# A change to a kernel

A Trainium2 kernel in Tile for eight cores. Each change is traced through the code before it is run; then its result is given, and at the end why.

## The inputs

From the reference program:

~~~python
D_MODEL = 2048
BATCH = 1
SEQ = 256
DEPTH = 1
DN_HEADS = 16
DN_DK = 128
DN_DV = 128
DN_CONV = 4
DN_CHUNK = 64
DN_QK = DN_HEADS * DN_DK
DN_V = DN_HEADS * DN_DV
DA_HEADS = 16
DA_HEAD_DIM = 64
DA_V_DIM = 2 * DA_HEAD_DIM
DA_QK = DA_HEADS * 2 * DA_HEAD_DIM
DA_V = DA_HEADS * DA_V_DIM
Q_BLOCK = 128
D_FF = -(-8 * D_MODEL // (3 * 256)) * 256
DEEPNORM_ALPHA = (2 * DEPTH) ** 0.25
DEEPNORM_BETA = (8 * DEPTH) ** -0.25
LN_EPS = 1e-5
RMS_EPS = 1e-6
IN_SIZES = (DN_QK, DN_QK, DN_V, DN_V, DN_HEADS, DN_HEADS, DA_QK, DA_QK, DA_V, D_MODEL, D_MODEL)
D_IN = sum(IN_SIZES)
kernel_name = 'hybrid_gdn_diffattn_alibi_deepnorm'
_drawn_inputs = setup_float32
def setup_float32(seed: int = 0) -> dict:
    key = jax.random.key(0)
    ks = jax.random.split(key, 16)
    f32 = jnp.float32
    bounds = _partition_bounds()
    def dense(k, shape, fan_in, gain=1.0):
        return jax.random.normal(k, shape, f32) * (gain * fan_in ** -0.5)
    col_scale = np.ones((D_IN,), np.float32)
    col_scale[bounds[2]:bounds[3]] = DEEPNORM_BETA
    col_scale[bounds[8]:bounds[9]] = DEEPNORM_BETA
    x = jax.random.normal(ks[0], (BATCH, SEQ, D_MODEL), f32)
    w_in = dense(ks[1], (DEPTH, D_MODEL, D_IN), D_MODEL) * jnp.asarray(col_scale)
    conv_w = dense(ks[2], (DEPTH, DN_CONV, 2 * DN_QK + DN_V), DN_CONV)
    a_log = jnp.log(jax.random.uniform(ks[3], (DEPTH, DN_HEADS), f32, 1.0, 16.0))
    dt = jnp.exp(jax.random.uniform(ks[4], (DEPTH, DN_HEADS), f32, math.log(1e-3), math.log(1e-1)))
    dt_bias = dt + jnp.log(-jnp.expm1(-dt))
    dn_norm_w = 1.0 + 0.02 * jax.random.normal(ks[5], (DEPTH, DN_DV), f32)
    da_lambda = 0.1 * jax.random.normal(ks[6], (DEPTH, 4, DA_HEAD_DIM), f32)
    da_norm_w = 1.0 + 0.02 * jax.random.normal(ks[7], (DEPTH, DA_V_DIM), f32)
    w_branch_a = dense(ks[8], (DEPTH, DN_V, D_MODEL), DN_V, DEEPNORM_BETA)
    w_branch_b = dense(ks[9], (DEPTH, DA_V, D_MODEL), DA_V, DEEPNORM_BETA)
    w_out = dense(ks[10], (DEPTH, D_MODEL, D_MODEL), D_MODEL, DEEPNORM_BETA)
    ln_g = 1.0 + 0.02 * jax.random.normal(ks[11], (DEPTH, 2, D_MODEL), f32)
    ln_b = 0.02 * jax.random.normal(ks[12], (DEPTH, 2, D_MODEL), f32)
    w_gate = dense(ks[13], (DEPTH, D_MODEL, D_FF), D_MODEL, DEEPNORM_BETA)
    w_up = dense(ks[14], (DEPTH, D_MODEL, D_FF), D_MODEL, DEEPNORM_BETA)
    w_down = dense(ks[15], (DEPTH, D_FF, D_MODEL), D_FF, DEEPNORM_BETA)
    return {'x': x, 'w_in': w_in, 'conv_w': conv_w, 'a_log': a_log, 'dt_bias': dt_bias,
            'dn_norm_w': dn_norm_w, 'da_lambda': da_lambda, 'da_norm_w': da_norm_w,
            'w_branch_a': w_branch_a, 'w_branch_b': w_branch_b, 'w_out': w_out,
            'ln_g': ln_g, 'ln_b': ln_b, 'w_gate': w_gate, 'w_up': w_up, 'w_down': w_down}
def setup_float32(seed=0):
    import zlib
    import numpy as np
    out = dict(_drawn_inputs(seed))
    spreads = {}
    factors = {'a_log': 3.048, 'dn_norm_w': 8.0, 'da_lambda': 3.354, 'da_norm_w': 8.0}
    for name, (base, spread) in spreads.items():
        noise = np.random.default_rng([zlib.crc32(name.encode()), seed]).standard_normal(out[name].shape)
        drawn = base * np.exp(spread * noise) if base else spread * noise
        out[name] = __import__('jax').numpy.asarray(drawn.astype(out[name].dtype))
    for name, factor in factors.items():
        out[name] = (out[name] * factor).astype(out[name].dtype)
    return out
def setup_inputs():
    return {k: jnp.asarray(v).astype(jnp.bfloat16) for k, v in setup_float32(0).items()}
~~~

## The kernel

This version passes the check below. Parts that the changes do not touch are left out, as marked.

~~~python
import ml_dtypes
import numpy as np
import concourse.bass as bass
from concourse import mybir
F32 = mybir.dt.float32
BF = mybir.dt.bfloat16
AF = mybir.ActivationFunctionType
OP = mybir.AluOpType
AX = mybir.AxisListType
ALPHA = 2.0 ** 0.25
RMS_EPS = 1e-6
LN_EPS = 1e-5
SQS = (128 * RMS_EPS * 2.0 ** 13) ** 0.5
SYNC = mybir.DependencyInfo(mybir.DependencyClass.Sync, mybir.DependencyReason.DATA)
ALL = ("core_a", "core_b", "hbm")
DQ, DK, DV, DZ, DB, DA_, AQ, AK, AV, GA, GB = (
    0, 2048, 4096, 6144, 8192, 8208, 8224, 10272, 12320, 14368, 16416)
def input_shard_spec():
    return {
        "a_log": (None, ALL),
        "dt_bias": (None, ALL),
        "w_branch_a": (None, None, ALL),
        "w_branch_b": (None, None, ALL),
        "w_out": (None, None, ALL),
        "w_gate": (None, None, ALL),
        "w_up": (None, None, ALL),
        "w_down": (None, None, ALL),
    }
def _consts():
# ... lines 30 to 46 left out
    off, parts, n = {}, [], 0
    for k, v in c.items():
        off[k] = (n, v.shape[1])
        parts.append(v.astype(np.float32))
# ... lines 51 to 60 left out
class Plan:
    def __init__(self):
        self.free = {"P": 0.0, "V": 0.0, "S": 0.0, "G": 0.0}
        self.ev, self.chains, self.cur, self.held = {}, [], None, {}
    def add(self, pri, gen, scope=None):
        self.chains.append({"pri": pri, "gen": gen, "t": 0.0, "last": None, "ev": [], "lock": None, "scope": scope})
    def op(self, eng, cost):
        c = self.cur
        if c is None:
            return
        start = max(self.free[eng], c["t"] + (0.2 if c["last"] not in (None, eng) else 0.0))
        self.free[eng] = c["t"] = start + cost
        c["last"] = eng
    def done(self, name, lag=0.0):
        self.ev[name] = (self.cur["t"] if self.cur else 0.0) + lag
    def side(self):
        return _Side(self)
    def release(self, name):
        self.held[name] -= 1
    def ready(self, c):
        if any(e not in self.ev for e in c["ev"]):
            return None
        if c["lock"] and self.held.get(c["lock"][0], 0) >= c["lock"][1]:
            return None
        t = c["t"] + (0.2 if c["last"] not in (None, "P") else 0.0)
        return max([t] + [self.ev[e] for e in c["ev"]])
    def run(self, hooks):
        while self.chains:
            for h in list(hooks):
                if not any(c["scope"] == h[0] for c in self.chains):
                    hooks.remove(h)
                    h[1]()
            now = self.free["P"]
            best = None
            for c in self.chains:
                r = self.ready(c)
                if r is None:
                    continue
                key = (0.0 if r <= now + 0.03 else r, c["pri"])
                if best is None or key < best[0]:
                    best = (key, c, r)
            if best is None:
                raise RuntimeError("no chain can go on: " + str([(c["pri"], c["ev"], c["lock"]) for c in self.chains]))
            c = best[1]
            self.free["P"] = max(now, best[2])
            c["t"] = max(c["t"], best[2])
            if c["lock"]:
                self.held[c["lock"][0]] = self.held.get(c["lock"][0], 0) + 1
            c["ev"], c["lock"], c["last"] = [], None, "P"
            self.cur = c
            try:
                y = next(c["gen"])
            except StopIteration:
                self.chains.remove(c)
                self.cur = None
                continue
            self.cur = None
            if isinstance(y, tuple):
                c["lock"] = y
            elif isinstance(y, list):
                c["ev"] = y
            elif isinstance(y, str):
                c["ev"] = [y]
class _Side:
    def __init__(self, plan):
        self.p = plan
    def __enter__(self):
        self.save = (self.p.cur["t"], self.p.cur["last"])
    def __exit__(self, *a):
        self.p.cur["t"], self.p.cur["last"] = self.save
class Eng:
    def __init__(self, real, key, plan):
        self._a = (real, key, plan)
    def __getattr__(self, name):
        real, key, plan = self._a
        fn = getattr(real, name)
        def call(*a, **k):
# ... lines 138 to 144 left out
            elif key == "V":
                aps = [x for x in list(a) + list(k.values()) if hasattr(x, "tensor")]
                fast = all(x.dtype == BF and x.tensor.name.split("_")[0] not in ("acc", "op", "dn") for x in aps)
                rate = 1.0
                if fast and name == "tensor_tensor":
                    rate = 2.0
                elif fast and name in ("tensor_scalar", "tensor_copy", "memset"):
                    rate = 4.0
                cost = (0.13 if name == "scalar_tensor_tensor" else 0.07) + n / 960.0 / rate
# ... lines 154 to 160 left out
def kernel(tc, ins, outs):
    nc = tc.nc
    plan = Plan()
    V, S, G, T = (Eng(e, k, plan) for e, k in ((nc.vector, "V"), (nc.scalar, "S"), (nc.gpsimd, "G"), (nc.tensor, "P")))
# ... lines 165 to 169 left out
    ET = mybir.EngineType
    with tc.sbuf_pool(name="sb", bufs=1) as sb, tc.psum_pool(name="ps", bufs=1) as pp:
        def t_(name, shape, dt=BF, tag=None, bufs=1):
            if tag is None:
                return sb.tile(shape, dt, name=name)
            return sb.tile(shape, dt, name=name, tag=tag, bufs=bufs)
        def d_(name, shape, dt=BF, tag=None, bufs=1):
            if tag is None:
                return dnp.tile(shape, dt, name=name)
            return dnp.tile(shape, dt, name=name, tag=tag, bufs=bufs)
        late = []
        def l_(name, shape, dt=BF, tag=None, bufs=1):
            if tag is None:
                return late[0].tile(shape, dt, name=name)
            return late[0].tile(shape, dt, name=name, tag=tag, bufs=bufs)
        cnt = [0]
        def ps(tag, shape, dt=F32):
            cnt[0] += 1
            return pp.tile(shape, dt, name=f"{tag}_{cnt[0]}", tag=tag, bufs={"acc": 2, "op": 2, "dn": 4}[tag])
# ... lines 189 to 194 left out
        hg = [[a[t][:].rearrange("p (r c) b -> p r c b", c=2) for a in (og[1], mg, hx)] for t in range(2)]
# ... lines 196 to 199 left out
        def ld(out, in_, us, name=None, eng=None, gap=0):
            d = (eng or nc.sync).dma_start(out=out, in_=in_)
            if gap and len(loads) >= gap:
                tc.add_manual_dep(d.ins, loads[-gap].ins.name, SYNC, reason="pace weight loads")
            loads.append(d)
            clock[0] += us
            if name:
                plan.ev[name] = clock[0] + 2.1
        cb = t_("cb", list(bfp.shape))
        C = {k: cb[:, o:o + n] for k, (o, n) in off.items()}
        dn_scope = tc.sbuf_pool(name="dnp", bufs=1)
        dnp = dn_scope.__enter__()
        xr = dnp.tile([128, 2, 2048], BF, name="xr", tag="x8", bufs=1)
# ... lines 213 to 215 left out
        wmid = {"k": wqkv[:, 0], "v": wqkv[:, 1], "q": wqkv[:, 2]}
        def ldx(j, eng):
            ld(xr[:, :, 512 * j:512 * j + 512], xv[:, :, 512 * j:512 * j + 512], 0.8, f"x{j}", eng)
        def ldk(j):
            ld(wmid["k"][:, 4 * j:4 * j + 4, :], win[:, 4 * j:4 * j + 4, wcol(DK)], 0.8, f"wk{j}")
# ... lines 221 to 225 left out
        wba = t_("wba", [128, 16, 32])
        ld(wba[:], win[:, :, DB:DB + 32], 0.9, "wba", nc.scalar)
        ald = t_("ald", [128, 4])
        nc.gpsimd.dma_start(out=ald[:, 0:2], in_=ins["a_log"][0, :].partition_broadcast(128))
        nc.gpsimd.dma_start(out=ald[:, 2:4], in_=ins["dt_bias"][0, :].partition_broadcast(128))
        pid = nc.sync.partition_id()
        def wcol(o):
            return bass.ds(pid * 256 + o, 256)
        cw4 = t_("cw4", [4, 3, 256])
        ld(cw4[:], ins["conv_w"][0].rearrange("j (s c) -> j s c", s=3)[:, :, bass.ds(pid * 256, 256)], 0.03, "cw4")
        for j in range(4):
            ldk(j)
# ... lines 238 to 249 left out
        for nm, o, q in (("k", DK, 4), ("v", DV, 4), ("aq", AQ, 4), ("ak", AK, 2), ("q", DQ, 4), ("z", DZ, 2), ("av", AV, 2), ("ga", GA, 2), ("gb", GB, 2)):
            for j in range(0 if nm == "k" else q):
                ks = slice(16 // q * j, 16 // q * (j + 1))
                ld(wmid[nm][:, ks, :], win[:, ks, wcol(o)], 3.18 / q, f"w{nm}{j}")
            if nm == "k":
                ld(cb[:, 128:], cb_d[:, 128:], 0.5, "cb")
            if nm == "aq":
                ld(cf[:], cf_d[:, :], 0.6)
                ld(slp[:], sl_d[bass.ds(pid, 1), :].partition_broadcast(128), 0.05, "cf")
                ld(nw[:, 0:1], ins["dn_norm_w"][0, :].unsqueeze(1), 0.05)
                ld(nw[:, 1:2], ins["da_norm_w"][0, :].unsqueeze(1), 0.05)
                ld(lmb[:], ins["da_lambda"][0].rearrange("a d -> d a"), 0.1)
                ld(lnr[0:16, :], ins["ln_g"][0, 0, :].rearrange("(k p) -> k p", p=128), 0.02)
                ld(lnr[16:32, :], ins["ln_b"][0, 0, :].rearrange("(k p) -> k p", p=128), 0.02, "small")
        for nm in ("w_branch_a", "w_branch_b", "w_out"):
            w = wmid[nm] = t_(nm, [128, 16, 256])
            v = ins[nm][0].rearrange("(k p) c -> p k c", p=128)
            for j in range(2):
                ks = slice(8 * j, 8 * j + 8)
                ld(w[:, ks, :], v[:, ks, :], 1.59, f"{nm}{j}", gap=3)
        with tc.collective(replica_groups=groups, shared_outs=shared, sems=20) as cc, \
                tc.manual_schedule(engines={ET.PE, ET.DVE, ET.Activation, ET.Pool}):
            sem = iter(cc.sems)
            trig = {}
            def gather(name, dst, src, pattern, how="repeat", us=3.4):
                s = next(sem)
                inc = cc.remote_dma_broadcast_einops(dst, src, remote_sem=s, **{how: pattern})
                cc.wait_inc(s, inc, acquire=[dst])
                trig[name] = cc.last_trigger
                plan.done("sent_" + name)
                plan.done(name, us)
            xT = t_("xT", [128, 16, 256])
            xown = t_("xown", [128, 2, 256], F32)
            U = [slice(0, 64), slice(64, 128)]
            ea = t_("ea", [128, 4], F32)
            w4 = d_("w4", [128, 16, 4])
            cw = d_("cw", [128, 6, 4])
            dg_ = d_("dgc", [128, 6, 4, 128])
            sil = d_("sil", [128, 6, 256])
            QKD = d_("QKD", [128, 4, 128])
            hbs = {nm: d_(f"hb{nm}", [128, 520], tag=f"hb{nm}")[:].rearrange("p (h c) -> p h c", h=2) for nm in "qkv"}
            for nm in "kvq":
                G.memset(hbs[nm][:, :, 0:4], 0.0)
            kt = d_("kt", [128, 4, 2, 128])
            aq = d_("aq", [128, 2, 2, 256])
            vn = d_("vn", [128, 4, 128])
            G.memset(QKD[:], 0.0)
            G.memset(kt[:], 0.0)
            G.memset(aq[:], 0.0)
            G.memset(vn[:], 0.0)
            S.activation(ea[:, 0:2], ald[:, 0:2], AF.Exp)
            S.activation(ea[:, 2:4], ea[:, 0:2], AF.Softplus)
            warm = d_("warm", [128, 512], tag="th", bufs=2)
            V.memset(warm[:], 0.0)
            wps_ = ps("dn", [128, 512])
            for _ in range(7):
                T.matmul(wps_[:], warm[:, 0:128], warm[:], start=True, stop=True)
            def setup():
                for j in range(4):
                    yield f"x{j}"
                    for kk in range(2):
                        p = ps("dn", [128, 2, 2, 128], BF)
                        for a in range(2):
                            k = 4 * j + 2 * kk + a
                            for t in range(2):
                                T.transpose(p[:, a, t, :], xr[:, t, 128 * k:128 * k + 128], C["ident"])
                        k = 4 * j + 2 * kk
                        with plan.side():
                            (V.tensor_copy if kk else S.copy)(xT[:, k:k + 2, :].rearrange("p a (t f) -> p a t f", t=2), p[:])
                            plan.done(f"xT{j}")
                plan.done("xT", 0.7)
            def convw():
                yield ["wba", "xT1"]
                V.tensor_copy(w4[:, :, 0:2], wba[:, :, bass.ds(pidv * 2, 2)])
                V.tensor_copy(w4[:, :, 2:4], wba[:, :, bass.ds(pidv * 2 + 16, 2)])
                plan.done("w4", 1.6)
                yield ["cw4", "xT1"]
                cwp = ps("dn", [128, 6, 4], BF)
                for s_ in range(3):
                    for h in range(2):
                        T.transpose(cwp[:, 2 * s_ + h, :], cw4[:, s_, 128 * h:128 * h + 128], C["ident"][0:4, 0:4])
                V.tensor_copy(cw[:], cwp[:])
                yield None
                for s_ in (1, 2, 0):
                    for h in range(2):
                        i_ = 2 * s_ + h
                        if s_ == 2 and h == 0:
                            yield "Rhl"
                        with plan.side():
                            (G if s_ == 0 else V).tensor_tensor(dg_[:, i_], C["ident"].unsqueeze(1).to_broadcast([128, 4, 128]), cw[:, i_, :].unsqueeze(2).to_broadcast([128, 4, 128]), OP.mult)
                            plan.free["V"] += 0.27 if s_ else 0.0
                            plan.done(f"dgc{s_}", 0.3)
                yield "silk"
                V.tensor_scalar(xown[:], xT[:, bass.ds(pidv * 2, 2), :], ALPHA, None, OP.mult)
            def block(nm, p, rows, evs, ts_=slice(0, 256)):
                w = wmid[nm]
                n = 0
                per = len(evs)
                for k0 in range(0, 16, 16 // per):
                    yield evs[k0 * per // 16]
                    for k in range(k0, k0 + 16 // per):
                        for h in range(2):
                            T.matmul(p[:, h, :], w[:, k, 128 * h:128 * h + 128], rows[:, k, ts_], start=(k == 0 and h == 0), stop=(k == 15), skip_group_check=True)
                            n += 1
                            if n % (4 if p.shape[2] == 128 else 2) == 0 and n < 32:
                                yield None
            def conv(s_, nm, pri):
                me = plan.cur
                yield [f"w{nm}0", "xT0"]
                yield ("acc", 2)
                acc = ps("acc", [128, 2, 256])
                yield from block(nm, acc, xT, [[f"w{nm}{j}", f"xT{j}"] for j in range(4)])
                hb = hbs[nm]
                with plan.side():
                    S.copy(hb[:, 0, 4:260], acc[:, 0, :])
                V.tensor_copy(hb[:, 1, 4:260], acc[:, 1, :])
                plan.release("acc")
                plan.done("main" + nm)
                me["pri"] = pri
                yield [f"dgc{s_}", "softplus"]
                cp_ = ps("dn", [128, 2, 256])
                for h in range(2):
                    for j in range(4):
                        T.matmul(cp_[:, h, :], dg_[:, 2 * s_ + h, j, :], hb[:, h, 1 + j:257 + j], start=(j == 0 and h == 0), stop=j == 3, skip_group_check=True)
                th = d_(f"th{s_}", [128, 2, 256], tag="th", bufs=2)
                S.activation(th[:], cp_[:], AF.Tanh, scale=0.5)
                V.scalar_tensor_tensor(sil[:, 2 * s_:2 * s_ + 2, :], th[:], 1.0, cp_[:], OP.add, OP.mult)
                plan.done("sil" + nm)
            phl = d_("phl", [128, 2, 4])
            nbeta = d_("nbeta", [128, 2, 2], F32)
            Rhl = d_("Rhl", [128, 2, 4, 64])
            Pc = d_("Pc", [128, 2, 4, 2])
            egs = d_("egs", [128, 16], F32)
            DTi = d_("DTi", [128, 4, 64])
            DTs = d_("DTs", [128, 4, 64])
            EGBs = []
            def decay():
                yield ["w4", "xT"]
                bap = ps("dn", [128, 2, 4])
                for t in range(2):
                    for k in range(16):
                        T.matmul(bap[:, t, :], xT[:, k, 128 * t:128 * t + 128], w4[:, k, :], start=(k == 0 and t == 0), stop=(k == 15), skip_group_check=True)
                za = d_("za", [128, 2, 2], F32)
                V.tensor_tensor(za[:], bap[:, :, 2:4], ald[:, 2:4].unsqueeze(1).to_broadcast([128, 2, 2]), OP.add)
                sp = d_("sp", [128, 2, 2], F32)
                S.activation(sp[:], za[:], AF.Softplus)
                plan.done("softplus")
                bt = d_("bt", [128, 2, 2], F32)
                with plan.side():
                    S.activation(bt[:], bap[:, :, 0:2], AF.Tanh, scale=0.5)
                    plan.free["S"] += 1.3
                V.tensor_tensor(sp[:], sp[:], ea[:, 0:2].unsqueeze(1).to_broadcast([128, 2, 2]), OP.mult)
                sp4 = sp[:].rearrange("p t h -> p (t h)")
                V.tensor_copy(phl[:, 0, :], sp4)
                V.tensor_tensor(phl[:, 1, :], sp4, phl[:, 0, :], OP.subtract)
                for i_ in range(2):
                    V.tensor_tensor(Rhl[:, i_], C["tri64"].unsqueeze(1).to_broadcast([128, 4, 64]), phl[:, i_, :].unsqueeze(2).to_broadcast([128, 4, 64]), OP.mult)
                plan.done("Rhl")
                for i_ in range(2):
                    G.tensor_tensor(Pc[:, i_], C["ch"].unsqueeze(1).to_broadcast([128, 4, 2]), phl[:, i_, :].unsqueeze(2).to_broadcast([128, 4, 2]), OP.mult)
                with plan.side():
                    V.tensor_scalar(nbeta[:], bt[:], -0.5, -0.5, OP.mult, OP.add)
                yield None
                dtp = ps("dn", [128, 4, 64])
                for u in range(2):
                    for i_ in range(2):
                        T.matmul(dtp[U[u]], C["sup"][U[u], U[u]], Rhl[U[u], i_], start=i_ == 0, stop=False, skip_group_check=True, tile_position=(64 * u, 64 * u))
                    T.matmul(dtp[U[u]], C["ident"][U[u], U[u]], C["big"][U[u]].unsqueeze(1).to_broadcast([64, 4, 64]), start=False, stop=True, skip_group_check=True, tile_position=(64 * u, 64 * u))
                S.activation(DTi[:], dtp[:], AF.Exp, scale=-1.0)
                V.tensor_tensor(DTs[:], DTi[:], C["id64"].unsqueeze(1).to_broadcast([128, 4, 64]), OP.subtract)
                plan.done("DTs")
                yield None
                gsp = ps("dn", [128, 16])
                for i_ in range(2):
                    T.matmul(gsp[:, 0:4], C["tri"], phl[:, i_, :], start=i_ == 0, stop=i_ == 1, skip_group_check=True)
                    T.matmul(gsp[:, 4:8], C["sup"], phl[:, i_, :], start=False, stop=i_ == 1, skip_group_check=True)
                    T.matmul(gsp[:, 8:16], C["ones"], Pc[:, i_].rearrange("p b c -> p (b c)"), start=False, stop=i_ == 1, skip_group_check=True)
                S.activation(egs[:], gsp[:], AF.Exp, scale=-1.0)
                plan.done("egs")
            def decayq():
                yield ["silq", "egs"]
                gbp = [ps("dn", [128, 4, 64]) for u in range(2)]
                for u in range(2):
                    for i_ in range(2):
                        T.matmul(gbp[u][:], C["ones"][U[u], :], Rhl[U[u], i_], start=i_ == 0, stop=i_ == 1, tile_position=(64 * u, 0))
                EGB = d_("EGB", [128, 520], tag="hbk")[:, 0:512].rearrange("p (u b c) -> p u b c", u=2, b=4)
                EGBs.append(EGB)
                for u in range(2):
                    S.activation(EGB[:, u], gbp[u][:], AF.Exp, scale=-1.0)
                plan.done("EGB")
            def kslice(h, n):
                return sil[:, 2 + h, 64 * n:64 * n + 64]
            def tile8(fn):
                for b in range(4):
                    for u in range(2):
                        fn(b, U[u], u)
            def prod(l_, r_):
                p = ps("dn", [128, 4, 64])
                tile8(lambda b, q, u: T.matmul(p[q, b, :], l_[q, b, :], r_[q, b, :], start=b == 0, stop=True, skip_group_check=True, tile_position=(64 * u, 64 * u)))
                return p
# ... lines 450 to 458 left out
            def delta():
# ... lines 460 to 463 left out
                ksp = ps("dn", [128, 4])
# ... lines 465 to 467 left out
                kkp = ps("dn", [128, 4, 64])
# ... lines 469 to 478 left out
                NT = d_("NT0", [128, 4, 64], tag="NT", bufs=2)
# ... lines 480 to 486 left out
                npp = ps("dn", [128, 4, 64], BF)
                tile8(lambda b, q, u: T.transpose(npp[q, b, :], NT[q, b, :], C["ident"][q, q], tile_position=(64 * u, 64 * u)))
                N = d_("N0", [128, 4, 64], tag="N", bufs=3)
                S.copy(N[:], npp[:])
                XT = d_("XT0", [128, 4, 64], tag="XT", bufs=2)
# ... lines 492 to 494 left out
                for lv in range(1, 7):
# ... lines 496 to 501 left out
                    if lv < 6:
                        N = d_(f"N{lv}", [128, 4, 64], tag="N", bufs=3)
                        with plan.side():
                            S.copy(N[:], n2[:])
                        if lv < 5:
                            NT = d_(f"NT{lv}", [128, 4, 64], tag="NT", bufs=2)
                            V.tensor_copy(NT[:], n2t[:])
                    if lv > 1:
# ... lines 510 to 515 left out
                        XT = XTn
                    yield None
                yield ["kg", "vt"]
                up = ps("dn", [128, 4, 128])
# ... lines 520 to 522 left out
                    wp = ps("dn", [128, 4, 64])
# ... lines 524 to 537 left out
                        wsp = ps("dn", [128, 2, 128])
# ... lines 539 to 546 left out
                        sp_ = ps("dn", [128, 2, 128])
# ... lines 548 to 558 left out
                kp = ps("dn", [128, 4, 128], BF)
# ... lines 560 to 572 left out
            def vtok():
                yield ["silv", "rk"]
                vp = ps("dn", [128, 4, 128], BF)
                for t in range(2):
                    for h in range(2):
                        T.transpose(vp[:, 2 * t + h, :], sil[:, 4 + h, 128 * t:128 * t + 128], C["ident"])
                for b in range(4):
                    S.activation(vt[:, b, :], vp[:, b, :], AF.Copy, scale=ks_[:, 2, b:b + 1])
                plan.done("vt")
# ... lines 582 to 587 left out
                qkp = ps("dn", [128, 4, 64])
# ... lines 589 to 661 left out
                lnp = ps("dn", [128, 32], BF)
# ... lines 663 to 666 left out
                lmp = ps("dn", [128, 2])
# ... lines 668 to 677 left out
                mp = ps("dn", [128, 2])
# ... lines 679 to 690 left out
                rp = ps("dn", [128, 2, 128])
# ... lines 692 to 714 left out
            def diff(t):
# ... lines 716 to 719 left out
                    def x8v(*shape):
                        n = int(np.prod(shape))
                        v = x8[:, pos[0]:pos[0] + n]
                        pos[0] += n
                        return v.rearrange("p (a b c) -> p a b c" if len(shape) == 3 else "p (a b) -> p a b", **dict(zip("abc", shape)))
# ... lines 725 to 728 left out
                W = 128 * (t + 1)
                rs = d_(f"rs{t}", [128, 2, 2], F32)
                nm_ = d_(f"nm{t}", [128, 2, 2], F32)
                for m in range(2):
                    sc = ps("dn", [128, 2, W])
                    for h in range(2):
                        T.matmul(sc[:, h, :], aq[:, m, h, 128 * t:128 * t + 128], ak[:, h, 0:W], start=h == 0, stop=True, skip_group_check=True)
                    V.tensor_tensor(sc[:], sc[:], bias[:, :, 256 - W:256], OP.add)
                    V.tensor_reduce(nm_[:, m, :], sc[:], AX.X, OP.max, negate=True)
                    with plan.side():
                        for h in range(2):
                            S.activation(ee[:, m, h, :], sc[:, h, :], AF.Exp, bias=nm_[:, m, h:h + 1], accum_out=rs[:, m, h:h + 1])
                    if m == 0:
                        yield None
                ri = d_(f"ri{t}", [128, 2, 2], F32)
                plan.cur["t"] += 0.7
                yield None
                V.reciprocal(ri[:], rs[:])
                V.tensor_scalar(ri[:, 1, :], ri[:, 1, :], nlam[:], None, OP.mult)
                for h in range(2):
                    V.tensor_scalar(ee[:, 1, h, :], ee[:, 1, h, :], ri[:, 1, h:h + 1], None, OP.mult)
                    V.scalar_tensor_tensor(pd[:, h, :], ee[:, 0, h, :], ri[:, 0, h:h + 1], ee[:, 1, h, :], OP.mult, OP.add)
                if t == 0:
                    plan.done("diff0")
                yield None
                ptp = ps("dn", [128, 2, t + 1, 128], BF)
# ... lines 755 to 761 left out
                for h in range(2):
                    for kt_ in range(t + 1):
                        T.matmul(op_[:, h, :], av[:, kt_, 128 * h:128 * h + 128], pT[:, h, kt_, :], start=(h == 0 and kt_ == 0), stop=kt_ == t, skip_group_check=True)
                yield from rms(op_, 1, t)
            x8t = []
            wAB = []
            def load_ab():
                yield "mainq"
                wA = sb.tile([128, 2, 16, 384], BF, name="wA", tag="W1", bufs=1)
                gv, uv = (ins[nm][0].rearrange("(k p) c -> p k c", p=128) for nm in ("w_gate", "w_up"))
                qs_ = [slice(4 * q, 4 * q + 4) for q in range(4)]
                for ks in qs_:
                    ld(wA[:, 0, ks, :], gv[:, ks, 0:384], 1.2, gap=3)
                    ld(wA[:, 1, ks, :], uv[:, ks, 0:384], 1.2, gap=3)
                yield "av"
                wB = sb.tile([128, 16, 640], BF, name="wB", tag="W2", bufs=1)
                for ks in qs_:
                    ld(wB[:, ks, 0:320], gv[:, ks, 384:704], 1.0, gap=2)
                    ld(wB[:, ks, 384:640], uv[:, ks, 384:640], 0.8, gap=2)
                for ks in (slice(0, 8), slice(8, 16)):
                    ld(wB[:, ks, 320:384], uv[:, ks, 640:704], 0.73, gap=2)
                wAB.extend((wA, wB))
                plan.done("wAB")
            def open_late():
                dn_scope.__exit__(None, None, None)
                scope = tc.sbuf_pool(name="late", bufs=1, reuse_waits="tile")
                late.append(scope.__enter__())
                late.append(scope)
                wd = l_("wd", [128, 6, 8, 256])
                late.append(wd)
                late.append(l_("lg", [128, 2048]))
                late.append(l_("lb", [128, 2048]))
                for t in range(2):
                    hT = l_(f"hT{t}", [128, 6, 128])
                    V.memset(hT[64:128, 5, :], 0.0)
                    hTs.append(hT)
                    xss.append(l_(f"xs{t}", [128, 2, 128]))
                    zb = l_(f"zb{t}", [128, 2, 134])
                    V.memset(zb[:], 0.0)
                    V.tensor_copy(zb[:, :, 128:130], lnco[:])
                    zbs.append(zb)
                V.tensor_scalar(lnca[:], lnco[:], 2.0 * ALPHA, None, OP.mult)
                plan.ev["late"] = max(plan.free.values())
            def load_wd():
                yield ["late", "sent_y0"]
                wd = late[2]
                first = len(loads)
                wv = ins["w_down"][0].rearrange("(r f) n -> r f n", r=8)
                for j in range(6):
                    n = 128 if j < 5 else 64
                    for r in (0, 4):
                        ld(wd[0:n, j, r:r + 4, :], wv[r:r + 4, 128 * j:128 * j + n, :].rearrange("r p n -> p r n"), 0.8, gap=2)
                for d in loads[first:first + 2]:
                    tc.add_manual_dep(d.ins, trig["y0"].ins.name, SYNC, reason="exchange first")
                for o in (0, 1024):
                    ld(late[3][:, o:o + 1024], ins["ln_g"][0, 1, o:o + 1024].partition_broadcast(128), 0.8, gap=2)
                    ld(late[4][:, o:o + 1024], ins["ln_b"][0, 1, o:o + 1024].partition_broadcast(128), 0.8, gap=2)
                plan.done("wd", 12.0)
            hTs, xss, zbs, ybs, bcs, pts = [], [], [], [], [], {}
            def merge(t):
                ts_ = slice(128 * t, 128 * t + 128)
                mm = [None, None]
                order = ((1, "w_branch_b", tgb, "gb"), (0, "w_branch_a", tga, "ga"))
                for br, nm, tg, gn in order:
                    yield [f"og{br}{t}", f"{gn}{t}_"]
                    yield ("acc", 2)
                    p = ps("acc", [128, 2, 128])
                    yield from block(nm, p, og[br][t], [f"{nm}0", f"{nm}1"], slice(0, 128))
                    m_ = t_(f"m{br}{t}", [128, 2, 128], F32, tag="mm", bufs=4)
                    V.scalar_tensor_tensor(m_[:], tg[:, :, ts_], 1.0, p[:], OP.add, OP.mult)
                    plan.release("acc")
                    mm[br] = m_
                mb = t_(f"mb{t}", [128, 2, 128], tag="mb", bufs=2)
                V.tensor_tensor(mb[:], mm[0][:], mm[1][:], OP.add)
                gather(f"mg{t}", mg[t][:], mb[:], "R p h f -> S p (R h) f")
                yield [f"mg{t}", "late"]
# ... lines 838 to 844 left out
                zb = zbs[t]
                V.scalar_tensor_tensor(yf[:], p[:], 0.5, xown[:, :, ts_], OP.mult, OP.add)
                plan.release("acc")
                with plan.side():
                    S.activation(zb[:, 0, 0:128], yf[:, 0, :], AF.Copy, scale=lnco[:, 0, 0:1])
                V.tensor_scalar(zb[:, 1, 0:128], yf[:, 1, :], lnco[:, 1, 0:1], None, OP.mult)
                with plan.side():
                    gather(f"z{t}", fy[t][:].rearrange("p (r f) -> p r f", r=8), zb[:].rearrange("p h f -> p (h f)"), "R p f -> S p R f")
                    trig[f"y{t}"] = cc.last_trigger
                    plan.done(f"sent_y{t}")
                with plan.side():
                    V.tensor_copy(yb[:], yf[:])
                S.activation(ysq[:], yf[:], AF.Square)
                yield None
                stp = ps("dn", [128, 2])
                for i_, src in enumerate((yb, ysq)):
                    for c in range(2):
                        T.matmul(stp[:, i_:i_ + 1], src[:, c, :], C["ones"][:, 0:1], start=(i_ == 0 and c == 0), stop=c == 1, skip_group_check=True)
                st = l_(f"st{t}", [128, 2], F32)
                V.tensor_scalar(st[:], stp[:], 1.0 / 2048, None, OP.mult)
                gather(f"y{t}", sg[t][:], st[:], "R p s -> S p R s", us=2.4)
            def ln1(t):
                yield f"y{t}"
                mv = l_(f"mv{t}", [128, 5], F32)
                V.tensor_reduce(mv[:, 0:2], sg[t][:].rearrange("p r s -> p s r"), AX.X, OP.add)
                dd = l_(f"dd{t}", [128, 2, 128])
                V.scalar_tensor_tensor(mv[:, 2:3], mv[:, 0:1], mv[:, 0:1], mv[:, 1:2], OP.mult, OP.subtract)
                V.tensor_scalar(mv[:, 2:3], mv[:, 2:3], -1.0, LN_EPS, OP.mult, OP.add)
                G.tensor_tensor(out=mv[:, 3:4], in0=mv[:, 2:3], in1=nhalf[:, 0:1], op=OP.pow)
                yield None
# ... lines 875 to 878 left out
                bp = ps("dn", [128, 2, 128])
# ... lines 880 to 886 left out
                G.tensor_tensor(xf[:], ybs[t][:], bc[:, 0:1, :].to_broadcast([128, 2, 128]), OP.mult)
                G.tensor_tensor(xf[:], xf[:], bc[:, 1:2, :].to_broadcast([128, 2, 128]), OP.add)
                for h in range(2):
                    G.tensor_scalar(xss[t][:, h, :], xf[:, h, :], lnca[:, h, 0:1], lnca[:, h, 1:2], OP.mult, OP.add)
                plan.done(f"xs{t}")
            def ffn(t):
# ... lines 893 to 895 left out
                for c in range(6):
# ... lines 897 to 900 left out
                    for i_ in range(1 if c == 5 else 2):
                        for k in range(16):
# ... lines 903 to 906 left out
                            else:
                                lw = wB[:, k, 256:384]
                            T.matmul(p[:, i_, :], lw, fy[t][:, 134 * k:134 * k + n_], start=(k == 0 and i_ == 0), stop=k == 15, skip_group_check=True)
                            if k % 4 == 3:
                                if k == 15 and (i_ or c == 5):
                                    plan.done(f"p{t}{c}")
                                yield None
            cgb = t_("cgb", [128, 6, 2, 2], F32)
            aabb = {}
            def act_a(t):
                for c in range(6):
# ... lines 918 to 924 left out
                    if t == 0:
                        V.tensor_copy(cgb[:, c, 0:nb, :], p[:, :, 128:130])
                    with plan.side():
                        for i_ in range(nb):
                            S.activation(aa[:, i_, :], bc[:, 1, :], AF.Identity, bias=cgb[:, c, i_, 1:2], scale=cgb[:, c, i_, 0:1])
                        plan.free["S"] += 0.22 * nb
                        plan.cur["t"] += 0.22 * nb
                        plan.done(f"a{t}{c}", 0.2)
                    V.tensor_tensor(bb[:, 0:nb, :], p[:, :, 0:128], bc[:, 0:1, :].to_broadcast([128, nb, 128]), OP.mult)
                    plan.done(f"b{t}{c}")
                    plan.release(("op", "acc")[c % 2])
            def act_b(t):
                for c in range(6):
                    yield [f"a{t}{c}", f"b{t}{c}"]
                    hT = hTs[t]
                    nb = 1 if c == 5 else 2
                    aa, bb = aabb[t, c]
                    V.tensor_tensor(bb[:, 0:nb, :], bb[:, 0:nb, :], aa[:, 0:nb, :], OP.add)
                    tt = l_(f"ft{t}{c}", [128, 128], tag="ft", bufs=2)
                    gg = l_(f"fgg{t}{c}", [128, 128], F32, tag="fgg", bufs=2)
                    q = slice(0, 64 if c == 5 else 128)
                    with plan.side():
                        if c == 5:
                            V.tensor_copy(bb[0:64, 1, :], bb[64:128, 0, :])
                    S.activation(tt[q], bb[q, 0, :], AF.Tanh, scale=0.5)
                    yield None
                    V.scalar_tensor_tensor(gg[q], tt[q], 1.0, bb[q, 0, :], OP.add, OP.mult)
                    V.tensor_tensor(hT[q, c, :], gg[q], bb[q, 1, :], OP.mult)
                    if c % 2:
                        gather(f"h{t}{c // 2}", hg[t][c // 2], hT[:, c - 1:c + 1, :], "R p c f -> S p R c f")
            def down(t):
                yield [f"h{t}0", "wd"]
                wd = late[2]
                p = ps("dn", [128, 256])
                for cp in range(3):
                    if cp == 2:
                        yield f"xs{t}"
                        for i_ in range(2):
                            T.matmul(p[:, 128 * i_:128 * i_ + 128], xss[t][:, i_, :], C["ident"], start=False, stop=False, skip_group_check=True)
                    yield f"h{t}{cp}"
                    for ci in range(2):
                        n = 64 if cp == 2 and ci else 128
                        for r in range(8):
                            T.matmul(p[:], hg[t][cp][0:n, r, ci, :], wd[0:n, 2 * cp + ci, r, :], start=(cp == 0 and ci == 0 and r == 0), stop=cp == 2, skip_group_check=True)
                            if r % 4 == 3 and not (ci and r == 7):
                                yield None
                b6 = l_(f"b6{t}", [128, 6], F32)
                with plan.side():
                    V.bn_stats(b6[:], p[:])
                    gather(f"bs{t}", bg[t][:], b6[:], "R p s -> S p R s", us=1.4)
                yo = l_(f"fyo{t}", [128, 256])
                S.copy(yo[:], p[:])
                gather(f"f{t}", fy[t][:, 0:2048].rearrange("p (r f) -> p r f", r=8), yo[:], "R p f -> S p R f", us=2.8)
            def final(t):
                yield f"bs{t}"
                mv = l_(f"fmv{t}", [128, 4], F32)
                V.bn_aggr(mv[:, 0:2], bg[t][:])
                V.tensor_scalar(mv[:, 1:2], mv[:, 1:2], 4 * LN_EPS, None, OP.add)
                G.tensor_tensor(out=mv[:, 2:3], in0=mv[:, 1:2], in1=nhalf[:, 0:1], op=OP.pow)
                V.scalar_tensor_tensor(mv[:, 3:4], mv[:, 0:1], -1.0, mv[:, 2:3], OP.mult, OP.mult)
                yield f"f{t}"
                us = [l_(f"fu{t}{q}", [128, 512], tag="fa" if q < 2 else "fb", bufs=3) for q in range(4)]
                def qs(a, q):
                    return a[:, 512 * q:512 * q + 512]
                def norm(q):
                    if q in (1, 2):
                        S.activation(us[q][:], qs(fy[t], q), AF.Identity, bias=mv[:, 3:4], scale=mv[:, 2:3])
                    else:
                        V.tensor_scalar(us[q][:], qs(fy[t], q), mv[:, 0:1], mv[:, 2:3], OP.subtract, OP.mult)
                def gain(q):
                    V.tensor_tensor(us[q][:], us[q][:], qs(late[3], q), OP.mult)
                def shift(q, eng=V, a=0, b=512):
                    eng.tensor_tensor(us[q][:, a:b], us[q][:, a:b], late[4][:, 512 * q + a:512 * q + b], OP.add)
                with plan.side():
                    norm(1)
                    norm(2)
                norm(0)
                norm(3)
                gain(0)
                with plan.side():
                    shift(0, G)
                gain(3)
                gain(1)
                with plan.side():
                    shift(1, G, 0, 256)
                shift(3)
# ... lines 1011 to 1013 left out
                for n, q in enumerate((0, 3, 1, 2)):
                    (nc.scalar if t and n % 2 else nc.sync).dma_start(out=outs[0][0][128 * t:128 * t + 128, 512 * q:512 * q + 512], in_=us[q][:])
            def start(f, *a):
                def g():
                    yield None
                    yield from f(*a)
                return g()
            for pri, gen, scope in (
                (0, setup(), "dn"), (1, convw(), "dn"), (2, decay(), "dn"), (2, delta(), "dn"),
                (10, start(conv, 1, "k", 1.5), "dn"), (11, start(conv, 2, "v", 4), "dn"), (14, start(conv, 0, "q", 4), "dn"),
# ... lines 1024 to 1031 left out
            ):
                plan.add(pri, gen, scope)
            plan.run([("dn", open_late)])
            late[1].__exit__(None, None, None)
~~~

## The check

Each version is built for the chip and then run in the instruction-level simulator with its race detector on. The run must end, and the outputs must be finite and agree with the reference within bounds. A version can fail by a data race, a semaphore race, a deadlock, NaN or inf, wrong values, a read of memory that it has not written, or a refusal by the build. The simulator fills memory that was never written with NaN and refuses most reads of bytes that still belong to an earlier tile. Tile gives a tile its slot at its first write; tiles of one tag take their slots in the order in which the code first writes them, while other ready work may be reordered; a deadlock over slots is found when the kernel is built.

## Change 1, to the kernel above

~~~diff
--- before.py
+++ after.py
@@ -108,6 +108,9 @@
                 self.held[c["lock"][0]] = self.held.get(c["lock"][0], 0) + 1
             c["ev"], c["lock"], c["last"] = [], None, "P"
             self.cur = c
+            _n=getattr(c["gen"],"__name__","?")+str(c["pri"])
+            if _n!=getattr(self,"_l",None) and 8.000000<self.free["P"]+8.6<200.000000: print("%.1f %s"%(self.free["P"]+8.6,_n),{k:round(v+8.6,1) for k,v in self.free.items() if k!="P"})
+            self._l=_n
             try:
                 y = next(c["gen"])
             except StopIteration:
@@ -284,7 +287,9 @@
             ea = t_("ea", [128, 4], F32)
             w4 = d_("w4", [128, 16, 4])
             cw = d_("cw", [128, 6, 4])
-            dg_ = d_("dgc", [128, 6, 4, 128])
+            dg_ = d_("dgc", [128, 4, 4, 128])
+            cwf = d_("cwf", [128, 2, 4], F32)
+            cvf = d_("cvf", [128, 2, 256], F32, tag="cvf")
             sil = d_("sil", [128, 6, 256])
             QKD = d_("QKD", [128, 4, 128])
             hbs = {nm: d_(f"hb{nm}", [128, 520], tag=f"hb{nm}")[:].rearrange("p (h c) -> p h c", h=2) for nm in "qkv"}
@@ -330,11 +335,10 @@
                         T.transpose(cwp[:, 2 * s_ + h, :], cw4[:, s_, 128 * h:128 * h + 128], C["ident"][0:4, 0:4])
                 V.tensor_copy(cw[:], cwp[:])
                 yield None
-                for s_ in (1, 2, 0):
+                V.tensor_copy(cwf[:], cw[:, 4:6, :])
+                for s_ in (1, 0):
                     for h in range(2):
                         i_ = 2 * s_ + h
-                        if s_ == 2 and h == 0:
-                            yield "Rhl"
                         with plan.side():
                             (G if s_ == 0 else V).tensor_tensor(dg_[:, i_], C["ident"].unsqueeze(1).to_broadcast([128, 4, 128]), cw[:, i_, :].unsqueeze(2).to_broadcast([128, 4, 128]), OP.mult)
                             plan.free["V"] += 0.27 if s_ else 0.0
@@ -366,9 +370,17 @@
                 plan.release("acc")
                 plan.done("main" + nm)
                 me["pri"] = pri
-                yield [f"dgc{s_}", "softplus"]
-                cp_ = ps("dn", [128, 2, 256])
-                for h in range(2):
+                yield [f"dgc{s_}", "softplus"] if s_ < 2 else "Rhl"
+                cp_ = ps("dn", [128, 2, 256]) if s_ < 2 else cvf
+                if s_ == 2:
+                    for h, eng in ((1, G), (0, V)):
+                        with plan.side():
+                            eng.tensor_scalar(cvf[:, h, :], hb[:, h, 1:257], cwf[:, h, 0:1], None, OP.mult)
+                            for j in range(1, 4):
+                                eng.scalar_tensor_tensor(cvf[:, h, :], hb[:, h, 1 + j:257 + j], cwf[:, h, j:j + 1], cvf[:, h, :], OP.mult, OP.add)
+                    plan.cur["t"] += 2.9
+                    yield None
+                for h in range(2 if s_ < 2 else 0):
                     for j in range(4):
                         T.matmul(cp_[:, h, :], dg_[:, 2 * s_ + h, j, :], hb[:, h, 1 + j:257 + j], start=(j == 0 and h == 0), stop=j == 3, skip_group_check=True)
                 th = d_(f"th{s_}", [128, 2, 256], tag="th", bufs=2)
@@ -793,7 +805,6 @@
                 late.append(l_("lb", [128, 2048]))
                 for t in range(2):
                     hT = l_(f"hT{t}", [128, 6, 128])
-                    V.memset(hT[64:128, 5, :], 0.0)
                     hTs.append(hT)
                     xss.append(l_(f"xs{t}", [128, 2, 128]))
                     zb = l_(f"zb{t}", [128, 2, 134])
@@ -807,10 +818,11 @@
                 wd = late[2]
                 first = len(loads)
                 wv = ins["w_down"][0].rearrange("(r f) n -> r f n", r=8)
-                for j in range(6):
-                    n = 128 if j < 5 else 64
+                for j in range(5):
                     for r in (0, 4):
-                        ld(wd[0:n, j, r:r + 4, :], wv[r:r + 4, 128 * j:128 * j + n, :].rearrange("r p n -> p r n"), 0.8, gap=2)
+                        ld(wd[:, j, r:r + 4, :], wv[r:r + 4, 128 * j:128 * j + 128, :].rearrange("r p n -> p r n"), 0.8, gap=2)
+                for r in range(2):
+                    ld(wd[64 * r:64 * r + 64, 5, 0:4, :], wv[:, 640:704, :].rearrange("(i r) p n -> r p i n", r=2)[r], 0.4, gap=2)
                 for d in loads[first:first + 2]:
                     tc.add_manual_dep(d.ins, trig["y0"].ins.name, SYNC, reason="exchange first")
                 for o in (0, 1024):
@@ -950,6 +962,8 @@
                     yield None
                     V.scalar_tensor_tensor(gg[q], tt[q], 1.0, bb[q, 0, :], OP.add, OP.mult)
                     V.tensor_tensor(hT[q, c, :], gg[q], bb[q, 1, :], OP.mult)
+                    if c == 5:
+                        V.tensor_copy(hT[64:128, c, :], hT[0:64, c, :])
                     if c % 2:
                         gather(f"h{t}{c // 2}", hg[t][c // 2], hT[:, c - 1:c + 1, :], "R p c f -> S p R c f")
             def down(t):
@@ -962,11 +976,15 @@
                         for i_ in range(2):
                             T.matmul(p[:, 128 * i_:128 * i_ + 128], xss[t][:, i_, :], C["ident"], start=False, stop=False, skip_group_check=True)
                     yield f"h{t}{cp}"
+                    if cp == 2:
+                        hh = hg[t][2][:, :, 1, :].rearrange("p (i r) f -> p i r f", r=2)
+                        with plan.side():
+                            V.tensor_copy(hh[64:128, :, 0, :], hh[64:128, :, 1, :])
                     for ci in range(2):
-                        n = 64 if cp == 2 and ci else 128
-                        for r in range(8):
-                            T.matmul(p[:], hg[t][cp][0:n, r, ci, :], wd[0:n, 2 * cp + ci, r, :], start=(cp == 0 and ci == 0 and r == 0), stop=cp == 2, skip_group_check=True)
-                            if r % 4 == 3 and not (ci and r == 7):
+                        last = cp == 2 and ci == 1
+                        for r in range(4 if last else 8):
+                            T.matmul(p[:], hh[:, r, 0, :] if last else hg[t][cp][:, r, ci, :], wd[:, 2 * cp + ci, r, :], start=(cp == 0 and ci == 0 and r == 0), stop=cp == 2, skip_group_check=True)
+                            if r % 4 == 3 and not last and not (ci and r == 7):
                                 yield None
                 b6 = l_(f"b6{t}", [128, 6], F32)
                 with plan.side():
~~~

### Trace

1. Hunks in order.
   - `Plan.run` prints the chain name and the engine clocks.
   - `dgc` goes from 6 to 4 middle entries. New tiles are `cwf` [128,2,4] F32 and `cvf` [128,2,256] F32 (tag `cvf`).
   - `convw` fills `cwf`, builds diagonals only for s_ = 1, 0, and drops the wait on "Rhl".
   - `conv` computes s_ = 2 with Pool and Vector instructions into `cvf` instead of matmuls into a "dn" bank.
   - `open_late` loses the memset of `hT[64:128, 5, :]`.
   - `load_wd` packs row block 5 in pairs of ranks.
   - `act_b` copies `hT[0:64, 5]` to partitions 64-127.
   - `down` copies half of `hh` in place and runs 4 matmuls in the last group instead of 8.

2. The print. `c["gen"]` is a generator object, so `__name__` exists, and `str(c["pri"])` takes an int or a float. `self._l` is read through `getattr` with a default. No instruction is emitted and no clock is changed.

3. `dgc` indices. The writer runs i_ = 2, 3 (s_ = 1), then 0, 1 (s_ = 0). The reader `dg_[:, 2 * s_ + h, j, :]` runs only under `range(2 if s_ < 2 else 0)`: 2, 3 for k and 0, 1 for q. All lie below 4. Space per partition: `dgc` gives back 2*4*128*2 = 2048 bytes, `cvf` takes 2*256*4 = 2048 and `cwf` takes 32. Growth is 32 bytes before padding; the pool total cannot be formed from the printed lines.

4. Could a chain wait for "dgc2", which is no longer posted? The printed waiter is `yield [f"dgc{s_}", "softplus"] if s_ < 2 else "Rhl"`. It parses as a yield of the conditional, so v waits on "Rhl", which `decay` posts after "softplus". `decay` does not depend on conv v: it needs "w4" and "xT". No cycle of events appears.

5. Is `cwf` written before conv v reads it? In `convw`, "w4" is posted with a lag of 1.6, and the next wait is on "cw4" and "xT1". `cw4`'s load is recorded before the k loads. `decay` may start only when "w4" and "xT" are ready; it then issues 32 matmuls and a long Scalar/Vector sequence before "Rhl". `convw` has priority 1 against 2 for `decay`, and against 11 for conv v. Its remaining steps (6 transposes, `V.tensor_copy(cw[:], cwp[:])`, one `yield None`, then `V.tensor_copy(cwf[:], cw[:, 4:6, :])`) become ready first and win ties. Emission is therefore cwf, then Rhl, then conv v, and the tile dependency orders V→G.

6. The arithmetic of the v convolution. The old sum was Σ_j of the diagonal of `cw[:, 4+h, j]` times `hb[:, h, 1+j:257+j]`. The new one is j = 0: `hb[:, h, 1:257]` times `cwf[:, h, 0:1]`; j = 1: columns 2:258; j = 3: columns 4:260, the last of the 260-wide half. `cwf[:, h]` = `cw[:, 4+h]`, the same entries. Accumulation is in F32. Columns 0:4 come from `G.memset`, and 4:260 from the Scalar copy (h = 0) and the Vector copy (h = 1). The result is the same up to rounding.

7. Operands and ordering there. Pool reads `hb`, `cwf` and `cvf`, all SBUF, so the Trainium skill's PSUM rule (GpSimd has no route to PSUM) is not touched. h = 1 is Pool's and h = 0 Vector's, in disjoint columns. Each Pool core rereads only its own 16 partitions, so the skill's GPSIMD page warning about partitions another core wrote does not apply; Vector's in-place chain has a same-engine read-after-write that Tile's tracked dependencies cover. All inputs start at partition 0, so no quadrant mismatch arises. Is `scalar_tensor_tensor` accepted on Pool? Pool already takes `tensor_scalar` with pointer scalars in `ln1`; no printed line uses this opcode there, and the Trainium skill does not forbid it. A residual risk of a build refusal stays.

8. Slots. `th` is rotated at `d_(f"th{s_}"...)` and written in the next instruction, with no yield between. `cvf` is a single tile. conv v now yields between its `cvf` work and `th`, but holds no "dn" bank at that point, so the four "dn" slots face one user fewer. The reads of `hbv` all precede "silv", as before. No slot cycle follows.

9. The removed memset. `hT[64:128, 5]` must be written before `gather(f"h{t}2", ..., hT[:, 4:6, :], ...)`. At c = 5, q is 0:64; `V.tensor_tensor(hT[q, c, :], ...)` is followed by `V.tensor_copy(hT[64:128, c, :], hT[0:64, c, :])`, then the gather because 5 % 2 is 1. All 128 partitions are written. The copy moves start partition 0 to 64 with one input, the reverse of the existing `bb[0:64, 1, :]` from `bb[64:128, 0, :]`. `hT`'s first write is now at c = 0, also on Vector, so the pool's reuse wait moves to that write.

10. The packed weights. `wv` is [8, 704, 256]; `(i r) p n -> r p i n` with r = 2 gives, for r = 0, ranks 0, 2, 4, 6 on partitions 0-63, and for r = 1, ranks 1, 3, 5, 7 on 64-127, in shape [64,4,256], which matches `wd[64r:64r+64, 5, 0:4, :]`. `wd[:, 5, 4:8]` is now unwritten. The last group runs `range(4)`, so its reads are `wd[:, 5, 0..3]`. The j = 0..4 loads cover 128 partitions, and the first two loads still get the dependency on `trig["y0"]`.

11. The packed activations. `hh` is `hg[t][2][:, :, 1, :]` split into (i, r). For i = 0, partitions 64-127 of slot 0 receive slot 1, which is rank 1's duplicate of its own 64 rows. For i = 3, slot 6 receives slot 7. Partitions 0-63 stay rank 2i. Against `wd[:, 5, i, :]` the contraction is rank 2i below and 2i+1 above: every rank exactly once. Source and destination slots are disjoint, so a 2-port Vector copy has no overlap problem.

12. Can the local write to `hx` race with the peers' writes? `yield f"h{t}{cp}"` puts the copy after the gather in the code, and `cc.wait_inc(s, inc, acquire=[dst])` makes accesses of `dst` wait for the increment. Each t has its own `hx[t]`, and no later printed gather targets it. The ci = 0 matmuls read only c = 0; the last four read c = 1, behind both the acquire and the Vector write.

13. Could Vector, blocked in that copy, stop a peer? The sends of `h{t}2` depend on instructions emitted earlier in every core's identical program, so each core reaches its send before its own blocking copy. The PSUM flags are unchanged: first matmul `start`, the rest add.

14. Weighing. No certain fault was found. The riskiest new access is the in-place Vector write into `hx`, closed by `acquire=[dst]` in `gather`; next is Pool's `scalar_tensor_tensor`, where a build refusal is possible but unsupported. The forecast is that the version passes.

Verdict before the run: it passes the check (chance of passing: 82 in 100).

### Result

The version was refused by the build.

~~~text
ValueError: I-530: Engine Pool is invalid for TensorScalarPtr instruction. Must be DVE. A scalar_tensor_tensor runs only on the Vector engine (DVE), and the compiler refuses the program. Use nc.vector.scalar_tensor_tensor
~~~

## Trying a fix

Steps 7 and 14 named this risk without settling it. In `conv`, `eng` is `G` for h = 1, so `eng.scalar_tensor_tensor` becomes the refused Pool TensorScalarPtr, I-530. Pool needs a separate product and addition; `ln1` already uses `G.tensor_scalar` and `G.tensor_tensor`, so the Pool half can remain.

~~~diff
--- before.py
+++ after.py
@@ -374,9 +374,14 @@
                 cp_ = ps("dn", [128, 2, 256]) if s_ < 2 else cvf
                 if s_ == 2:
+                    cvt = d_("cvt", [128, 256], F32, tag="th", bufs=2)
                     for h, eng in ((1, G), (0, V)):
                         with plan.side():
                             eng.tensor_scalar(cvf[:, h, :], hb[:, h, 1:257], cwf[:, h, 0:1], None, OP.mult)
                             for j in range(1, 4):
-                                eng.scalar_tensor_tensor(cvf[:, h, :], hb[:, h, 1 + j:257 + j], cwf[:, h, j:j + 1], cvf[:, h, :], OP.mult, OP.add)
+                                if h == 0:
+                                    V.scalar_tensor_tensor(cvf[:, h, :], hb[:, h, 1 + j:257 + j], cwf[:, h, j:j + 1], cvf[:, h, :], OP.mult, OP.add)
+                                else:
+                                    G.tensor_scalar(cvt[:], hb[:, h, 1 + j:257 + j], cwf[:, h, j:j + 1], None, OP.mult)
+                                    G.tensor_tensor(cvf[:, h, :], cvf[:, h, :], cvt[:], OP.add)
                     plan.cur["t"] += 2.9
                     yield None
~~~

Only Vector now issues `scalar_tensor_tensor`; Pool multiplies into `cvt` and adds. `cvt` takes 256*4 = 1024 bytes, the size of a `th` slot, so the pool does not grow. It is written and last read before the next yield, so its rotation brings no visible slot cycle. A fault elsewhere, hidden by the build refusal, remains possible: the packed `hx` copy or the dropped memset. Both look sound, so passing is likely. Chance of passing: 84 in 100.

The patched version passed the check.

The run confirms that the build accepts the Pool half once product and addition are separate, and that the check passes; the patched version was not run on a chip. The patch cures the fault and keeps the split over Pool and Vector. It costs one more Pool instruction per tap for j = 1, 2, 3, six instead of three, and takes one extra turn of the `th` tag. The printed code shows no other place to mend. No run tested the other hunks alone.

## Why change 1 failed

The rule that decides the case comes from the build's message: a `scalar_tensor_tensor` runs only on the Vector engine. Before the change, the v convolution was a set of matmuls, and every printed `scalar_tensor_tensor` was issued through `V`, so nothing in these lines could meet the refusal.

On a chip. The build refuses this version, so no program exists and nothing reaches a chip.

The trace in hindsight. Step 7 went wrong. It asked "Is `scalar_tensor_tensor` accepted on Pool?" and answered that "the Trainium skill does not forbid it", treating that as permission and `G.tensor_scalar` in `ln1` as a near precedent. A precedent for one instruction does not cover another. The printed code showed the pattern: `G` receives `memset`, `tensor_tensor` and `tensor_scalar`, while `scalar_tensor_tensor` appears in many places before the change and always on `V`. The cost model in `call` names `"scalar_tensor_tensor"` under `key == "V"`. This was a strong hint, though not proof, and step 14 ranked the risk second, as "unsupported".

The trace named no second fault, and the run showed none.

To carry over. When a change moves an instruction to another engine, check that exact instruction on that engine, not a related one: `scalar_tensor_tensor` runs only on Vector, although Pool takes `tensor_scalar` with per-partition scalars. An engine chosen through a loop variable needs the check for each value it takes.
